# A change to a kernel

A Trainium2 kernel in raw Bass. Each change is traced through the code before it is run; then its result is given, and at the end why.

## The inputs

From the reference program:

~~~python
D_MODEL = 1024
BATCH = 1
SEQ = 1024
DEPTH = 1
D_MIX = D_MODEL
D_SGU = D_MIX // 2
SGU_GROUPS = 4
SGU_GROUP_DIM = D_SGU // SGU_GROUPS
CHUNK = 128
N_HEADS = 8
HEAD_DIM = (D_MIX - D_SGU) // N_HEADS
N_KV_HEADS = 2
GQA_GROUP = N_HEADS // N_KV_HEADS
ROT_DIM = HEAD_DIM // 4
ROPE_THETA = 500000.0
IDX_HEADS = 8
IDX_DIM = 64
TOPK_MAX = 256
Q_BLOCK = 128
D_FF = 4 * D_MODEL
EPS = 1e-6
COL_SIZES = (D_SGU, D_SGU,
             N_HEADS * HEAD_DIM,
             N_KV_HEADS * HEAD_DIM,
             N_KV_HEADS * HEAD_DIM,
             IDX_HEADS * IDX_DIM,
             IDX_DIM,
             IDX_HEADS)
D_IN = sum(COL_SIZES)
_first_inputs = first_inputs
_narrow_inputs = first_inputs
RWKV_WIDTH = D_MODEL // 2
RWKV_HEAD = 64
RWKV_HEADS = RWKV_WIDTH // RWKV_HEAD
DECAY_LORA = 64
AAA_LORA = 64
GATE_LORA = 128
LNX_EPS = 64e-5
DECAY_SCALE = math.exp(-0.5)
SSM_WIDTH = D_MODEL // 2
SSM_GROUP = 16
SSM_GROUPS = SSM_WIDTH // SSM_GROUP
SSM_STATE = 64
def setup_inputs(seed=0):
    out = dict(first_inputs(seed))
    for name, value in second_inputs(seed + 1).items():
        if name != "x":
            out[name + "_2"] = value
    return out
def setup_inputs(seed=0):
    import zlib
    import numpy as np
    out = dict(_drawn_inputs(seed))
    spreads = {}
    factors = {}
    for name, (base, spread) in spreads.items():
        noise = np.random.default_rng([zlib.crc32(name.encode()), seed]).standard_normal(out[name].shape)
        drawn = base * np.exp(spread * noise) if base else spread * noise
        out[name] = __import__('jax').numpy.asarray(drawn.astype(out[name].dtype))
    for name, factor in factors.items():
        out[name] = (out[name] * factor).astype(out[name].dtype)
    return out
~~~

## The kernel

This version passes the check below. Parts that the changes do not touch are left out, as marked.

~~~python
from contextlib import ExitStack, nullcontext
import numpy as np
import concourse.bass as bass
from concourse import mybir
P = 128
S = 1024
D = 1024
HALF = 512
KT = D // P
NT = S // P
D_SGU = 512
HEADS = 8
# ... lines 13 to 70 left out
class Core:
# ... lines 72 to 104 left out
    def sbuf(self, ctx, name, shape, dt=F32):
        n = self.names[name] = self.names.get(name, 0) + 1
# ... lines 107 to 114 left out
    def pair(self, ctx, name, shape):
        return [self.sbuf(ctx, name + part, shape, F32R)[:] for part in ("_high", "_low")]
# ... lines 117 to 145 left out
    def wait(self, n=None):
# ... lines 147 to 150 left out
def split(dve, chain, x, high, low):
# ... lines 152 to 154 left out
    return dve.tensor_tensor(out=low, in0=x, in1=high.bitcast(F32), op=ALU.subtract)
def round_tile(act, K, k, x, high):
    act.activation(high[:, k, :], x[:, k, :], ACT.Copy).then_inc(K.tile_high.sem, 1)
def rest_of_tile(dve, K, high0, k, x, high, low):
    dve.wait_ge(K.tile_high.sem, high0 + k + 1)
    dve.tensor_tensor(out=low[:, k, :], in0=x[:, k, :], in1=high[:, k, :].bitcast(F32), op=ALU.subtract) \
# ... lines 161 to 169 left out
def rms_norm(nc, K, ctx, src, tiles, out, gain, bias=None, add=None, size=None, eps="eps",
             side=None, store=None):
# ... lines 172 to 277 left out
def opening(nc, K, x, of, cos, sin, room, w_val):
# ... lines 279 to 281 left out
    with ExitStack() as ctx:
# ... lines 283 to 285 left out
        part, row, sq = room[:, 0, :], room[0:1, 1, :], room[:, 2:4, :]
# ... lines 287 to 297 left out
        _, after = K.turn_of_ring()
# ... lines 299 to 308 left out
        with nc.Block(no_gpsimd_drain=True) as block:
            @block.sync
            def _(sp):
# ... lines 312 to 314 left out
                for half in range(2):
                    tiles = slice(4 * half, 4 * half + 4)
# ... lines 317 to 327 left out
            def _(pe):
# ... lines 329 to 352 left out
                for t in range(KT):
                    mm = pe.matmul(psum[:, 6, t:t + 1], part[:, t * P:(t + 1) * P], K.const("ones")[:, 0:1],
# ... lines 355 to 368 left out
            def _(dve):
                c = Chain(dve, K.dve_done)
                def add_slab(i):
                    s = by_dve[i]
                    k, to = s % KT, part if s < KT else second
# ... lines 374 to 397 left out
                reduce_angle(dve, c, sin[:], turns, angle, 0.0)
# ... lines 399 to 419 left out
            def _(act):
# ... lines 421 to 439 left out
                act.activation(cos[:], sin[:], ACT.Abs).then_inc(K.act_done.sem, 1)
                act.wait_ge(K.act_done.sem, act0 + 2)
                act.activation(cos[:], cos[:], ACT.Sin, scale=-1.0, bias=quarter[:]).then_inc(K.act_done.sem, 1)
                act.activation(sin[:], sin[:], ACT.Sin).then_inc(K.act_done.sem, 1)
# ... lines 444 to 454 left out
PARTNER = [i + 8 if i % 16 < 8 else i - 8 for i in range(32)]
SCORED = [7, 6, 5, 4, 3, 2]
# ... lines 457 to 464 left out
GROUPS = ((0, 1, 2), (3, 4), (5, 6, 7))
LAST_ROTATED = (8, 9)
TURN = 16
# ... lines 468 to 473 left out
def rotate_and_score(nc, K, x, parts, rot, cos, sin, packed, partner, score, val, w_idx, w_val, bits):
# ... lines 475 to 479 left out
    ahead, after = K.turn_of_ring()
    assert ahead
    steps = [(b, h) for b in SCORED for h in range(HEADS)]
    wide = HEADS * len([b for b in SCORED if b >= 4])
    pairs_by_tile = [sum(n for (t, _), n in PAIRS_BEFORE.items() if t == tile) for tile in range(N)]
    assert 2 * sum(pairs_by_tile) == len(steps)
    with ExitStack() as ctx:
# ... lines 487 to 489 left out
        group_of = {t: g for g, tiles in enumerate(GROUPS) for t in tiles}
# ... lines 491 to 495 left out
        (rows_packed, swapped, times_sin, times_cos, rotated, scores_ready, relu_done, score_added, causal_done) = (
            K.flag(n).sem for n in ("rot_rows_packed", "rot_swapped", "rot_times_sin", "rot_times_cos", "rotated",
# ... lines 498 to 506 left out
        def first_bank(i):
            return 4 + 2 * (i % 2) if i < wide else 4 + i % 4
        def dots(i):
            n = (steps[i][0] + 1) * P
            return two(first_bank(i))[:, 0:n] if i < wide else psum[:, first_bank(i), 0:n]
        def relu(i):
            n = (steps[i][0] + 1) * P
            return rot[:, N - 2 + i % 2, 0:n] if i < wide else rot[:, N - 1, i % 2 * HALF:i % 2 * HALF + n]
        with nc.Block(no_gpsimd_drain=True) as block:
# ... lines 516 to 547 left out
            def _(pe):
                def score_pair(p):
                    if p in (0, 2):
                        wait_unpacked(pe, len(GROUPS[0]) if p == 0 else QI + 4)
                    if p:
                        pe.wait_ge(relu_done, 2 * p if 2 * p <= wide else 2 * p - 2)
                    for i in (2 * p, 2 * p + 1):
                        b, h = steps[i]
                        rows, n = slice((h % 2) * HD, (h % 2 + 1) * HD), (b + 1) * P
# ... lines 557 to 571 left out
                for t in range(N):
# ... lines 573 to 575 left out
                    for k in range(KT):
                        for _ in range(PAIRS_BEFORE.get((t, k), 0)):
                            score_pair(p)
                            p += 1
                        if t == 0:
                            pe.wait_ge(K.tile_split.sem, tile0 + k + 1)
                        at = slice(k * P, (k + 1) * P)
                        for m, (w, v) in enumerate(((w_high, high), (w_high, low), (w_low, high))):
                            for h in range(2):
                                mm = pe.matmul(psum[:, 2 * (t % 2) + h, :], w[:, t % 2, at],
                                               v[:, k, h * HALF:(h + 1) * HALF], start=(k == 0 and m == 0),
                                               stop=(k == KT - 1 and m == 2))
                    mm.then_inc(K.slab_used.sem, 1)
                pe.wait_ge(relu_done, len(steps))
                K.stay_busy(pe, 4, 5)
            @block.scalar
            def _(act):
                def round_w(t):
                    act.wait_ge(K.slab_loaded[t % RING].sem, loaded0[t % RING] + 16 * (t // RING + 1))
                    act.activation(w_high[:, t % 2, :], K.ring[:, t % RING, :], ACT.Copy).then_inc(K.slab_high.sem, 1)
                def make_relu(i):
                    act.wait_ge(scores_ready, i + 1)
                    if i == 0:
                        act.wait_ge(mod_added.sem, mod_added.n + FIRST_BY_RING)
                    elif i == wide:
                        act.wait_ge(score_added, i)
                    elif i >= 2:
                        act.wait_ge(score_added, i - 1)
                    act.activation(relu(i), dots(i), ACT.Relu, scale=HD ** -0.5).then_inc(relu_done, 1)
                round_w(0)
                for k in range(KT):
                    round_tile(act, K, k, x, high)
                round_w(1)
                i = 0
                for t in range(N):
                    for _ in range(2 * pairs_by_tile[t]):
                        make_relu(i)
                        i += 1
                    wait_used(act, t)
                    if t >= N - 2:
                        act.wait_ge(score_added, 2 * sum(pairs_by_tile[:t + 1]))
                    act.activation(rot[:, t, :], two(2 * (t % 2)), ACT.Copy).then_inc(K.acc_free.sem, 1)
                    if t + 2 < N:
                        round_w(t + 2)
            @block.gpsimd
            def _(pool):
                def pack(t):
                    at = 2 * TURN * GROUPS[group_of[t]].index(t)
                    pool.wait_ge(K.acc_free.sem, kept0 + t + 1)
                    if at == 0 and t:
                        wait_unpacked(pool, t)
                    for h in range(2):
                        pool.dma_start(packed[at + h * TURN:at + (h + 1) * TURN, :], rot[h * HD:h * HD + TURN, t, :]) \
                            .then_inc(rows_packed, 16)
                def unpack(g):
                    pool.wait_ge(rotated, g + 1)
                    for n, t in enumerate(GROUPS[g]):
                        for h in range(2):
                            at = 2 * TURN * n + h * TURN
                            pool.dma_start(rot[h * HD:h * HD + TURN, t, :], packed[at:at + TURN, :]).then_inc(unpacked.sem, 16)
                def mask_own(b, fill, wait_for):
                    if wait_for:
                        pool.wait_ge(score_added, wait_for)
                    own = score[:, score_at(b) + b * P:score_at(b + 1)]
                    pool.affine_select(out=own, in_=own, pattern=[[-1, P]], compare_op=ALU.is_ge, fill=fill,
                                       base=0, channel_multiplier=1).then_inc(causal_done, 1)
                for bit in range(31):
                    pool.memset(bits[:, 0, bit:bit + 1], (2 << bit) - 1)
                    pool.memset(bits[:, 1, bit:bit + 1], 1 << bit)
                for g, tiles in enumerate(GROUPS):
                    for t in tiles:
                        pack(t)
                    unpack(g)
                pool.memset(score[:, 0:score_at(2)], 0.0).then_inc(causal_done, 1)
                pool.wait_ge(causal_done, 1)
                for b in (0, 1):
                    mask_own(b, AWAY, 0)
                for a, b in enumerate(SCORED):
                    mask_own(b, FAR, HEADS * (a + 1))
                pool.wait_ge(causal_done, 3 + len(SCORED))
            @block.vector
            def _(dve):
                def split_w(t):
# ... lines 659 to 675 stand in the diff
                    dve.tensor_scalar(w_idx[:, n, :], psum[:, 4 + n % 4, P:P + HEADS], HEADS ** -0.5, None,
                                      op0=ALU.mult).then_inc(values_copied.sem, 1)
                def add_mod(q):
                    n, k = divmod(q, KT)
                    if q < FIRST_BY_RING:
                        slab = slots[q % 4]
                        dve.wait_ge(landed[q % 4].sem, landed0[q % 4] + 16 * (q // 4 + 1))
                    else:
                        m = q - FIRST_BY_RING
                        slab = K.ring[:, 2 + m % 2, :]
                        dve.wait_ge(K.slab_loaded[2 + m % 2].sem, loaded0[2 + m % 2] + 16 * (2 + m // 2 + 1))
                    to, weight = x[:, n, :], K.silu_c[:, k:k + 1]
                    if k == 0:
                        ins = dve.tensor_scalar(to, slab, weight, None, op0=ALU.mult)
                    else:
                        dve.wait_ge(mod_added.sem, mod_added.n + q)
                        ins = dve.scalar_tensor_tensor(out=to, in0=slab, scalar=weight, in1=to, op0=ALU.mult,
                                                       op1=ALU.add)
                    ins.then_inc(mod_added.sem, 1)
                def add_head(i):
                    b, h = steps[i]
                    n = (b + 1) * P
                    to, w = score[:, score_at(b):score_at(b) + n], w_idx[:, b, h:h + 1]
                    dve.wait_ge(relu_done, i + 1)
                    if h == 0:
                        if i == 0:
                            dve.wait_ge(mod_added.sem, mod_added.n + FIRST_BY_RING)
                        ins = dve.tensor_scalar(to, relu(i), w, None, op0=ALU.mult)
                    else:
                        dve.wait_ge(score_added, i)
                        ins = dve.scalar_tensor_tensor(out=to, in0=relu(i), scalar=w, in1=to, op0=ALU.mult, op1=ALU.add)
                    ins.then_inc(score_added, 1)
                split_w(0)
                for k in range(KT):
                    rest_of_tile(dve, K, xhigh0, k, x, high, low)
                    copy_values(k)
                split_w(1)
                dve.wait_ge(K.tile_split.sem, tile0 + KT)
                i = j = 0
                for t in range(N):
                    many = 2 * pairs_by_tile[t]
                    if 1 <= t and t + 1 < N:
                        split_w(t + 1)
                    adds = MOD_ADDED_IN[t] if t < len(MOD_ADDED_IN) else 0
                    for n in range(4):
                        for _ in range(adds // 4 + (n < adds % 4)):
                            add_mod(j)
                            j += 1
# ... lines 724 to 731 stand in the diff
    K.acc_free.n += N
    K.tile_high.n += KT
    for f, many in ((mod_added, LATER), (unpacked, 32 * (N - len(LAST_ROTATED))), (values_made, NT),
                    (values_copied, NT)) + tuple((f, 16 * FIRST_BY_RING // 4) for f in landed):
        f.n += many
    K.tile_split.n += KT
    for t in range(N):
        K.slab_loaded[t % RING].n += 16
    for q in range(FIRST_BY_RING, LATER):
        K.slab_loaded[2 + q % 2].n += 16
GATED_SQUARES, GATED_SUM = (0, 1, 4), 0
def select_and_gate(nc, K, parts, merged, score, bits, rot, found, cos, sin, packed):
    high, low = parts
    zu = merged[:, 0:4, :]
    TILES = len(SCORED)
    NARROW, FOLDS = TILES - 1, 3
    UNFOLDED = (0, 10, 11, 12, 13, 14, 15, 20, 21, 22, 26, 29)
    folded = [i for i in range(31) if i not in UNFOLDED]
    LEFT = (SCORED[NARROW] + 1) * P >> (FOLDS - 1)
    ours, theirs = slice(SIGNED, TILES), slice(0, SIGNED)
    slabs = 2 * RING
    ahead, after = K.turn_of_ring()
    assert ahead
    with ExitStack() as ctx:
        def ints(name, shape):
            return K.sbuf(ctx, name, shape, I32)
        K.sbuf(ctx, "room_of_h_high", [P, 4, S])
        zv = K.sbuf(ctx, "gate_tokens", [P, NT, D_SGU])
        K.sbuf(ctx, "room_of_h_low", [P, 4, S])
        w_high = K.sbuf(ctx, "weight_high", [P, 2, KT * P], F32R)
        w_low = K.sbuf(ctx, "weight_low", [P, 2, KT * P], F32R)
        power = K.sbuf(ctx, "minus_half", [P, 1])
        above = K.sbuf(ctx, "above", [P, 2, S], mybir.dt.uint8)
        signs = K.sbuf(ctx, "signs", [P, SIGNED, S], mybir.dt.bfloat16)
        count = K.sbuf(ctx, "count", [P, TILES])
        below = K.sbuf(ctx, "below_zero", [P, TILES])
        most, side, grow = (K.sbuf(ctx, n, [P, SIGNED]) for n in ("most_less", "side", "to_next"))
        take, sign, test, top = (ints(n, [P, TILES]) for n in ("bit_taken", "sign_bits", "test_bits", "top_bit"))
        step = ints("step_bits", [P, 31, TILES])
        w = K.sbuf(ctx, "w_spatial", [P, 4, P])
        bias = K.sbuf(ctx, "b_spatial", [P, 4, P])
        ms = K.sbuf(ctx, "mean_squares", [P, NT, 4])
        marks = K.sbuf(ctx, "marks", [P, (SCORED[NARROW] + 1) * P])[:]
        partner = K.sbuf(ctx, "rot_partners", [P, S])
        mixed = [rot[:, 2 + m // 2, m % 2 * HALF:(m % 2 + 1) * HALF] for m in range(4)] * 2
        mixed[6:8] = [merged[:, 4, m * HALF:(m + 1) * HALF] for m in range(2)]
        gated_squares = [rot[:, o, :] for o in GATED_SQUARES]
        gated_squared = K.sq_ready
        scrap = mixed[0]
        used0, loaded0, load0 = K.slab_used.n, [f.n for f in K.slab_loaded], K.load_done.n
        pool0, pe0 = K.pool_done.n, K.pe_done.n
        mod_made = K.shared_flag("mod_added")
        (slab_rounded, slab_split, token_ready, token_gelued, gate_gelued, squared, mean_made, power_set, inverted, normed, mask_made,
         mix_ready, mix_biased, test_made, signs_counted, narrow_folded, rows_packed, rotated) = (K.flag(n).sem for n in (
             "gate_slab_rounded", "gate_slab_split", "token_ready", "token_gelued", "gate_gelued", "gate_squared", "gate_mean",
             "minus_half_set", "gate_inverted", "gate_normed", "gate_mask_made", "mix_ready", "mix_biased", "test_made",
             "signs_counted", "narrow_folded", "last_rot_rows_packed", "last_rows_rotated"))
        unpacked, turned_rows = K.shared_flag("rot_last_unpacked"), slice(0, 2 * TURN * len(LAST_ROTATED))
        def half_of(t, part):
            return part[:, t // 2, (t % 2) * HALF:(t % 2 + 1) * HALF]
        with nc.Block(no_gpsimd_drain=True) as block:
            @block.sync
            def _(sp):
                sp.dma_start(w[:], K.dram["w_spatial"]).then_inc(K.load_done.sem, 16)
                sp.dma_start(bias[:], K.dram["b_spatial"].broadcast_to([P, 4, P])).then_inc(K.load_done.sem, 16)
                sp.wait_ge(K.shared_flag("rot_unpacked").sem, K.shared_flag("rot_unpacked").n)
                for n, t in enumerate(LAST_ROTATED):
                    for h in range(2):
                        at, of = (2 * n + h) * TURN, h * HD
                        sp.dma_start(packed[at:at + TURN, :], rot[of:of + TURN, t, :]).then_inc(rows_packed, 16)
                        for u in range(2):
                            sp.dma_start(partner[at + 8 * u:at + 8 * u + 8, :], rot[of + 8 - 8 * u:of + 16 - 8 * u, t, :]) \
                                .then_inc(rows_packed, 16)
                for s in range(RING, slabs):
                    sp.wait_ge(K.slab_used.sem, used0 + s + 1)
                    sp.dma_start(K.ring[:, s % RING, :], K.dram["w_u"][s - RING]) \
                        .then_inc(K.slab_loaded[s % RING].sem, 16)
                prefetch(sp, K, after, used0, slabs)
                sp.wait_ge(rotated, 3)
                for n, t in enumerate(LAST_ROTATED):
                    for h in range(2):
                        at = (2 * n + h) * TURN
                        sp.dma_start(rot[h * HD:h * HD + TURN, t, :], packed[at:at + TURN, :]).then_inc(unpacked.sem, 16)
            @block.tensor
            def _(pe):
                def tokens(n, k, first, last):
                    slot, cols, at = k // 2, slice(k % 2 * D_SGU, (k % 2 + 1) * D_SGU), slice(n * P, (n + 1) * P)
# ... lines 819 to 840 left out
                def gate(t):
# ... lines 842 to 848 left out
                    for k in range(4):
                        at = slice(k * P, (k + 1) * P)
# ... lines 851 to 897 left out
            def _(act):
# ... lines 899 to 939 left out
                for i in range(31):
                    count_signs(i)
                    for n in GELUS.get(i, ()):
# ... lines 943 to 953 left out
            def _(pool):
# ... lines 955 to 964 left out
                def rest_of_slab(slot):
                    pool.wait_ge(slab_rounded, slot + 1)
                    pool.tensor_tensor(out=w_low[:, slot, :], in0=K.ring[:, slot, :], in1=w_high[:, slot, :].bitcast(F32),
                                       op=ALU.subtract).then_inc(slab_split, 1)
                def rest_of_half(t):
                    pool.wait_ge(slab_rounded, 2 + t + 1)
                    pool.tensor_tensor(out=half_of(t, w_low), in0=K.ring[:, t, 0:HALF], in1=half_of(t, w_high).bitcast(F32),
                                       op=ALU.subtract).then_inc(slab_split, 1)
# ... lines 973 to 988 left out
                def rotate_last(part):
                    rows, other = packed[turned_rows, :], partner[turned_rows, :]
                    if part == 0:
                        pool.wait_ge(rows_packed, 6 * 16 * len(LAST_ROTATED))
                        ins = pool.tensor_tensor(out=rows, in0=rows, in1=cos[turned_rows, :], op=ALU.mult)
                    elif part == 1:
                        ins = pool.tensor_tensor(out=other, in0=other, in1=sin[turned_rows, :], op=ALU.mult)
                    else:
                        pool.wait_ge(rotated, 2)
                        ins = pool.tensor_tensor(out=rows, in0=rows, in1=other, op=ALU.subtract)
                    ins.then_inc(rotated, 1)
# ... lines 1000 to 1009 left out
                for i in range(31):
# ... lines 1011 to 1022 left out
                    for n in SCALED.get(i, ()):
                        scale(n)
                    for t in REST.get(i, ()):
                        rest_of_half(t)
                    for m in GATED.get(i, ()):
# ... lines 1028 to 1032 left out
            def _(dve):
# ... lines 1034 to 1100 left out
                wide = [P, 31, TILES]
                c(dve.tensor_tensor(out=step[:], in0=bits[:, 0, :].unsqueeze(2).broadcast_to(wide),
                                    in1=sign[:].unsqueeze(1).broadcast_to(wide), op=ALU.bitwise_and))
                c(dve.tensor_tensor(out=step[:], in0=step[:], in1=bits[:, 1, :].unsqueeze(2).broadcast_to(wide),
# ... lines 1105 to 1108 left out
                for i in range(31):
# ... lines 1110 to 1113 left out
                    for m in BIASED.get(i, ()):
# ... lines 1115 to 1151 left out
def attend(nc, K, rot, val, never, found, out, gated):
# ... lines 1153 to 1170 left out
    with ExitStack() as ctx:
# ... lines 1172 to 1220 left out
        for i in range(len(steps)):
            masked_first.append(max([bank_user.get(bank, -1) + 1 for bank in logit_banks(i)]))
# ... lines 1223 to 1228 left out
        with nc.Block(no_gpsimd_drain=True) as block:
# ... lines 1230 to 1254 left out
            def _(pe):
                def logits(p):
# ... lines 1257 to 1259 left out
                    for lo in range(0, n, HALF):
                        w = min(HALF, n - lo)
                        for i in pair:
# ... lines 1263 to 1265 left out
                            rows = slice((u % 2) * HD, (u % 2 + 1) * HD)
# ... lines 1267 to 1282 left out
                def values(a, part):
                    b = order[a]
                    if part == 0:
# ... lines 1286 to 1290 left out
                    for k in range(part * (b + 1) // 4, (part + 1) * (b + 1) // 4):
# ... lines 1292 to 1295 left out
                    if part == 3:
# ... lines 1297 to 1318 left out
                for p in range(pairs + 5):
# ... lines 1320 to 1329 left out
                    if p == pairs + 1:
                        for part in range(4):
                            values(NT - 1, part)
# ... lines 1333 to 1386 left out
            def _(dve):
# ... lines 1388 to 1390 left out
                def select(j, part):
                    s, n = never[:, score_at(SCORED[j]):score_at(SCORED[j] + 1)], (SCORED[j] + 1) * P
                    found_j, same, at = found[:, j:j + 1].bitcast(F32), equal[:, 0:n], rank[:, 0:n]
                    if part == 0:
                        c(dve.tensor_scalar(above[:, 0:n], s, found_j, None, op0=ALU.is_gt, op1=ALU.add,
                                            accum_out=count[:]))
                    if part == 1:
                        c(dve.tensor_scalar(same, s, found_j, AWAY, op0=ALU.not_equal, op1=ALU.mult))
                    if part == 2:
                        c(dve.tensor_scalar(need[:], count[:], -AWAY, AWAY * TOPK, op0=ALU.mult, op1=ALU.add))
                        c(dve.tensor_tensor_scan(at, away[:].broadcast_to([P, n]), same, 0.0, ALU.add, ALU.subtract))
                    if part == 3:
                        c(dve.scalar_tensor_tensor(out=same, in0=at, scalar=need[:], in1=same, op0=ALU.subtract,
                                                   op1=ALU.min))
                    if part == 4:
# ... lines 1406 to 1468 left out
def mix_and_ffn(nc, K, x_twin, room_twin, hid_twin, weights, x_from, w_up, w_down, gain, bias, first, x_dram, kept, out=None, shared_block=None):
# ... lines 1470 to 1472 left out
    ahead, after = K.turn_of_ring()
    assert ahead
    halves = (slice(0, HALF), slice(HALF, S))
# ... lines 1476 to 1481 left out
    def tiles(buf, i, n=1):
# ... lines 1483 to 1513 left out
    for n, (what, _) in enumerate(steps):
        w_landed.append((w_landed[n - 3] if n >= 3 else 0) + 16 * W_LOADS[what])
        tiles_by.append((tiles_by[-1] if n else 0) + (2 if what == "p65" else 1) * OUTS)
        w_adds_by.append((w_adds_by[-1] if n else 0) + {"p65": 2, "p7": 1, "p3": 1}.get(what, 0))
    made = [0]
    with ExitStack() as ctx:
# ... lines 1520 to 1536 left out
        def term(buf, plain_buf, i):
            low = slice((8 * i + 4) * HALF, (8 * i + 8) * HALF)
# ... lines 1539 to 1580 left out
        h11_relu, relu_done = relus_done, Share(relus_done, PAIRS)
# ... lines 1582 to 1643 left out
        def next_w(n):
            at = slice(n * KT * P, (n + 1) * KT * P)
            return pair_high[:, 0:4 * HALF][:, at], pair_high[:, 4 * HALF:8 * HALF][:, at]
        ahead_of_next = [next_w(n) for n in range(2)] if first else None
        with nc.Block(no_gpsimd_drain=True) if shared_block is None else nullcontext(shared_block) as block:
            @block.sync
            def _(sp):
# ... lines 1651 to 1687 left out
                def load_w(n):
# ... lines 1689 to 1704 left out
                    elif what == "p65":
                        at = slice((u % 2) * HALF, (u % 2 + 1) * HALF)
# ... lines 1707 to 1810 left out
            def _(pe):
                def sum_of(bank, of, begins=True, ends=True):
                    return pe.matmul(psum[:, bank, :], ones, of, start=begins, stop=ends)
                def mix(half, t, inside=None):
# ... lines 1815 to 1818 left out
                    for k in range(KT):
                        if t == 0:
                            wait(pe, pair_split, half * KT + k + 1)
                        at = slice(k * P, (k + 1) * P)
# ... lines 1823 to 2334 left out
            def _(dve):
                def rest(high, low, of):
                    return dve.tensor_tensor(out=low, in0=of, in1=plain(high), op=ALU.subtract)
# ... lines 2338 to 2405 left out
                def rest_of_first_h(k):
# ... lines 2407 to 2409 left out
                    if bias is None:
                        ins = dve.tensor_tensor(out=low, in0=of, in1=high, op=ALU.subtract)
                    else:
                        ins = dve.scalar_tensor_tensor(out=low, in0=of, scalar=bias(k), in1=high, op0=ALU.add, op1=ALU.subtract)
# ... lines 2414 to 2416 left out
                def wide(at):
                    return at.rearrange("p (t f) -> p t f", f=HALF)
                def make_term(of, a, b, sign=None):
                    if sign is None:
                        ins = dve.tensor_tensor(out=wide(of[2]), in0=a, in1=b, op=ALU.subtract)
                    else:
                        ins = dve.scalar_tensor_tensor(out=wide(of[2]), in0=a, scalar=-1.0, in1=b, op0=ALU.mult, op1=ALU.subtract)
# ... lines 2424 to 2454 left out
                def hidden_terms(i):
# ... lines 2456 to 2460 left out
                    dve.tensor_tensor(out=slots[:, 0:2, :], in0=slots[:, 3:5, :],
                                      in1=h12[i % 2].rearrange("p (s f) -> p s f", s=1).to_broadcast([P, 2, HALF]),
                                      op=ALU.subtract).then_inc(t_hid.sem, 1)
                    wait(dve, t_hid, 3 * i + 1)
                    dve.scalar_tensor_tensor(out=tiles(of, 2), in0=tiles(of, 1), scalar=-1.0, in1=tiles(of, 3), op0=ALU.mult,
                                             op1=ALU.subtract).then_inc(t_hid.sem, 1)
                    wait(dve, t_hid, 3 * i + 2)
                    wait(dve, h21_made, i + 1)
                    dve.scalar_tensor_tensor(out=tiles(of, 5), in0=tiles(of, 2), scalar=-1.0, in1=tiles(of, 6), op0=ALU.mult,
                                             op1=ALU.subtract).then_inc(t_hid.sem, 1)
# ... lines 2471 to 2504 left out
                def add_second(h, t, count):
                    add_scaled(h, t, output_of(h, t), 40, count, tmp_down, root_o_down, ALU.add if t < OUTS else ALU.subtract)
# ... lines 2507 to 2554 left out
                for m in range(PAIRS + 1):
# ... lines 2556 to 2572 left out
                    if m == 10:
# ... lines 2574 to 2580 left out
                        make_term(t2, wide(t1[2]), quarter(1, 1), -1.0)
                    if m == 11:
                        wait(dve, t_made, 2)
                        make_term(t4, wide(t2[2]), quarter(0, 1), -1.0)
                        wait(dve, t_rounded, 1)
                        dve.tensor_tensor(out=wide(b22[1]), in0=quarter(1, 1), in1=plain(wide(b22[0])), op=ALU.subtract) \
# ... lines 2587 to 2617 left out
                for n in range(STEPS):
# ... lines 2619 to 2627 left out
                    if n == 40:
                        for t in range(OUTS):
# ... lines 2630 to 2632 left out
                            else:
                                add_output(residual(1, OUTS + t), residual(1, OUTS + t), OUTS + t, ALU.subtract)
# ... lines 2635 to 2651 left out
                    if not first and 42 <= n < 46:
                        wait(dve, c_added, OUTS + n - 42 + 1)
                        add_early(1, OUTS + n - 42, tiles(y21, n - 42), 2 * OUTS + n - 42 + 1, ALU.subtract)
# ... lines 2655 to 2706 left out
                else:
                    for t in range(OUTS):
                        wait(dve, tile_ended, tiles_by[STEPS - 2] + t + 1)
                        add_output(residual(0, OUTS + t), residual(0, OUTS + t), t, ALU.subtract)
# ... lines 2711 to 2751 left out
def shift_and_features(nc, K, h, parts, parts_dram, decay_dram, gate_dram, mag, s5_dram, w_ahead, block):
# ... lines 2753 to 2762 left out
    ahead, after = K.turn_of_ring()
# ... lines 2764 to 2779 left out
    ACT_EVENTS += ["dt", "sin", "cos", "half", "exp_small"]
# ... lines 2781 to 2783 left out
    with ExitStack() as ctx:
# ... lines 2785 to 2795 left out
        M, B = SSM_TILES, BLOCK
        dt, are, small, em, theta, turns, cos, sin, half, t0, t1, nr, ar, ai, rden, cr, ci = (
# ... lines 2798 to 2819 left out
        def lag_rows(g, s):
            at = ((g + s) % 2) * HD
            return slice(at, at + 16)
        def lag_columns(s):
            at = s // 2 % 4 * P
            return slice(at, at + P)
# ... lines 2826 to 2829 left out
        def wide(x, n):
# ... lines 2831 to 2836 left out
        def of_heads(odd):
            return slice(odd * HD, (odd + 1) * HD)
# ... lines 2839 to 2845 left out
        def at(g):
            return slice(g * HALF, (g + 1) * HALF)
# ... lines 2848 to 2861 left out
        with nullcontext():
            @block.vector
            def _(dve):
# ... lines 2865 to 2879 left out
                def rates_and_run(j, g):
# ... lines 2881 to 2892 left out
                    done(("before", j, g), dve.tensor_tensor(out=tmp[:, g, :], in0=run[:, g, :], in1=rate[:, g, :],
                                                             op=ALU.subtract))
# ... lines 2895 to 2931 left out
                def small_angles():
# ... lines 2933 to 2936 left out
                    reduce_angle(dve, c, sin[:], turns[:], theta[:], 0.0)
# ... lines 2938 to 2948 left out
                def coefficients():
# ... lines 2950 to 2959 left out
                    c(dve.tensor_tensor(out=ai[:], in0=mag[:], in1=sin[:], op=ALU.mult))
# ... lines 2961 to 2966 left out
                    for o, x, y, op in ((cr, are[:], a_im, ALU.add), (ci, a_im, are[:], ALU.subtract)):
# ... lines 2968 to 2971 left out
                def decay_powers():
# ... lines 2973 to 2978 left out
                    for n in (2, 4, 8):
# ... lines 2980 to 2982 left out
                        c(dve.tensor_tensor(out=pw[:, 0, :, n], in0=t0[:], in1=t1[:], op=ALU.subtract))
                        c(dve.scalar_tensor_tensor(out=pw[:, 1, :, n], in0=pr, scalar=2.0, in1=pi, op0=ALU.mult,
                                                   op1=ALU.mult))
                        if n < 8:
                            more = n - 1
                            nr_, ni_ = wide(pw[:, 0, :, n], more), wide(pw[:, 1, :, n], more)
                            er, ei = pw[:, 0, :, 1:n], pw[:, 1, :, 1:n]
                            for o, x, y, op in ((0, er, ei, ALU.subtract), (1, ei, er, ALU.add)):
# ... lines 2991 to 2994 left out
                def inputs_scaled():
                    dve.wait_ge(K.load_done.sem, s5_load0 + 16 * LOADS)
                    for o, x, y, op in ((b1, b_re, b_im, ALU.subtract), (b2, b_im, b_re, ALU.add)):
                        c(dve.tensor_tensor(out=o, in0=x, in1=wide(cr[:], 16), op=ALU.mult))
                        c(dve.tensor_tensor(out=t16, in0=y, in1=wide(ci[:], 16), op=ALU.mult))
# ... lines 3000 to 3004 left out
                def inputs_to_state(o):
# ... lines 3006 to 3009 left out
                    x, y, op = ((b1, b2, ALU.subtract), (b2, b1, ALU.add))[o]
# ... lines 3011 to 3014 left out
                def state_to_outputs(o):
                    if o == 0:
                        c(dve.tensor_scalar(c_im[:], c_im[:], -1.0, None, op0=ALU.mult))
                    x, y, op = ((c_re, c_im, ALU.add), (c_im, c_re, ALU.subtract))[o]
# ... lines 3019 to 3030 left out
                def phase_powers():
                    c(dve.tensor_copy(power[:, 0, 0, :], cos[:]))
                    c(dve.tensor_copy(power[:, 1, 0, :], sin[:]))
                    for m in range(1, 10):
# ... lines 3035 to 3037 left out
                        c(dve.tensor_tensor(out=power[:, 0, m, :], in0=t0[:], in1=t1[:], op=ALU.subtract))
# ... lines 3039 to 3044 left out
                def more_phases(m, parts_of=(0, 1)):
                    n = 1 << m
                    pc, ps = wide(power[:, 0, m + 3, :], n), wide(power[:, 1, m + 3, :], n)
                    er, ei = table[:, 0, :, 0:n], table[:, 1, :, 0:n]
                    part = product.rearrange("p s m c -> p (s m c)")[:, 0:M * n].rearrange("p (s n) -> p s n", n=n)
                    for o in parts_of:
                        x, y, op = ((er, ei, ALU.subtract), (ei, er, ALU.add))[o]
                        c(dve.tensor_tensor(out=table[:, o, :, n:2 * n], in0=x, in1=pc, op=ALU.mult))
                        c(dve.tensor_tensor(out=part, in0=y, in1=ps, op=ALU.mult))
                        c(dve.tensor_tensor(out=table[:, o, :, n:2 * n], in0=table[:, o, :, n:2 * n],
                                            in1=part, op=op))
# ... lines 3056 to 3112 left out
            def _(sp):
# ... lines 3114 to 3150 left out
                def load_state_space():
                    sp.wait_ge(act_sem, act_at["a", WT - 1, 1])
                    for to, name in ((b_re, "b_re"), (b_im, "b_im"), (c_re, "c_re"), (c_im, "c_im")):
                        for g in range(2):
                            rows = slice(g * HD, (g + 1) * HD)
# ... lines 3156 to 3215 left out
            def _(pe):
                c = Chain(pe, K.pe_done)
                def product(n, inside=None):
# ... lines 3219 to 3223 left out
                    for k in range(KT):
                        if k == KT // 2 and inside:
                            inside()
                        cols = slice(k * P, (k + 1) * P)
# ... lines 3228 to 3232 left out
                def part_of_half(n, g, k):
                    cols = slice(k * P, (k + 1) * P)
# ... lines 3235 to 3254 left out
                def rates(j, g):
                    cols = slice(j * P, (j + 1) * P)
# ... lines 3257 to 3321 left out
            def _(act):
# ... lines 3323 to 3361 left out
                    act.wait_ge(dve_sem, dve_at["before", j, g])
# ... lines 3363 to 3378 left out
                def angles():
                    act.wait_ge(dve_sem, made["angles"])
                    for name, x in (("sin", sin), ("cos", cos), ("half", half)):
# ... lines 3382 to 3392 left out
                for n in range(N):
# ... lines 3394 to 3400 left out
                    if n in (22, 23):
                        copy_stage(n - 22, (win_turned, n - 21), (slice(0, P),))
# ... lines 3403 to 3439 left out
def proj_slot(n, part):
    return 2 - 2 * (n % 2) + part
def rwkv_chunks(nc, K, parts_dram, con, decay, y, bonus, gate, room, more_room, u_tokens, u_dram, block, w_parts):
    H, LEVELS = HEADS, 4
    TURNS = 4
    with ExitStack() as ctx:
# ... lines 3446 to 3490 left out
        ROWS = (slice(0, HD), slice(HD, P))
# ... lines 3492 to 3504 left out
        def tokens(n):
            return slice(n * P, (n + 1) * P)
        def chunk(c):
            return slice(c * CH, (c + 1) * CH)
# ... lines 3509 to 3515 left out
        with nullcontext():
# ... lines 3517 to 3533 left out
            def _(pe):
# ... lines 3535 to 3540 left out
                def scores(n, jj):
# ... lines 3542 to 3557 left out
                    for jp in range(2):
                        j = 2 * jj + jp
                        for c in range(2):
                            for odd in range(2):
                                cols = slice(jp * 256 + c * P, jp * 256 + (c + 1) * P)
# ... lines 3563 to 3598 left out
                def turn_ends(n):
                    pe.wait_ge(low_masked, n + 1)
                    for c in range(2):
                        for j in range(WT):
                            mm = pe.transpose(psum[:, 6 + c, j * P:(j + 1) * P], pair(n, slice(0, P), BETA_END, j, c),
# ... lines 3604 to 3642 left out
                def wide(rows, bank):
                    return lambda k, odd, j: psum[rows(k, odd), 2 * (j // 2) + bank(k, odd), j % 2 * P:(j % 2 + 1) * P]
                def solve_first(n):
                    pe.wait_ge(tt_made, (LEVELS + 1) * (n + 1))
                    pe.wait_ge(bv_copied, n + 1)
                    products = by_quadrant(wide(lambda k, odd: ROWS[k], lambda k, odd: odd),
# ... lines 3649 to 3654 left out
                def solve_across(n):
                    pe.wait_ge(off_made, n + 1)
                    pe.wait_ge(x0_copied, 2 * n + 1)
                    products = by_quadrant(wide(lambda k, odd: ROWS[odd], lambda k, odd: k),
# ... lines 3659 to 3663 left out
                def solve_last(n):
                    pe.wait_ge(x1_made, 2 * n + 1)
                    products = by_quadrant(wide(lambda k, odd: ROWS[k], lambda k, odd: odd),
# ... lines 3667 to 3890 left out
            def _(dve):
# ... lines 3892 to 3928 left out
                def make_x1(n):
                    for q in range(2):
                        at = slice(2 * q, 2 * q + 2)
# ... lines 3932 to 4087 left out
def u2_tokens(nc, K, parts, room, con, decay, decay_dram, block):
    high, low = parts
    used0, loaded0 = K.slab_used.n, [f.n for f in K.slab_loaded]
    ahead, after = K.turn_of_ring()
    assert ahead and WT == RING
    with ExitStack() as ctx:
# ... lines 4094 to 4103 left out
        with nullcontext():
            @block.sync
            def _(sp):
# ... lines 4107 to 4110 left out
                for half, rows in enumerate((slice(0, HD), slice(HD, P))):
# ... lines 4112 to 4120 left out
            def _(dve):
# ... lines 4122 to 4126 left out
                for i, k in enumerate(reversed(range(KT))):
                    at = slice(k * P, (k + 1) * P)
# ... lines 4129 to 4131 left out
                    dve.tensor_tensor(out=w_low[:, :, at], in0=x, in1=w_high[:, :, at].bitcast(F32),
                                      op=ALU.subtract).then_inc(K.slab_split.sem, 1)
# ... lines 4134 to 4137 left out
            def _(pe):
                for i, k in enumerate(reversed(range(KT))):
                    pe.wait_ge(K.slab_split.sem, split0 + i + 1)
                    at = slice(k * P, (k + 1) * P)
                    for m in range(BLOCK):
# ... lines 4143 to 4145 left out
                        for part, (x, w) in enumerate(((high, w_high), (high, w_low), (low, w_high))):
                            mm = pe.matmul(K.psum[:, m, :], x[:, k, j:S:BLOCK], w[:, :, at],
                                           start=(i == 0 and part == 0), stop=(i == KT - 1 and part == 2))
# ... lines 4149 to 4169 left out
def ssm_steps(nc, K, s5, u, places):
# ... lines 4171 to 4202 left out
    def state_inputs(pe, four):
# ... lines 4204 to 4206 left out
        for o in range(2):
            for i in range(4):
                for g in range(2):
                    rows = slice(g * HD, (g + 1) * HD)
# ... lines 4211 to 4216 left out
    def turn_inputs(c, four):
        dve = c.eng
        tiles = slice(4 * four, 4 * four + 4)
# ... lines 4220 to 4229 left out
        for o, op in ((0, ALU.add), (1, ALU.subtract)):
# ... lines 4231 to 4240 left out
    def turn_states(c, four):
        dve = c.eng
        tiles = slice(4 * four, 4 * four + 4)
# ... lines 4244 to 4251 left out
        for o, (out, op) in enumerate(((x_re, ALU.subtract), (x_im, ALU.add))):
# ... lines 4253 to 4258 left out
def rwkv_output(nc, K, out, y, parts, w_parts, g_a, gate_dram, s5, s5_dram, u_dram, last_tile, ssm, block):
# ... lines 4260 to 4267 left out
    ahead, after = K.turn_of_ring()
# ... lines 4269 to 4273 left out
    with nullcontext():
# ... lines 4275 to 4295 left out
        with nullcontext():
# ... lines 4297 to 4389 left out
            def _(dve):
# ... lines 4391 to 4395 left out
                def rest_of_y(g, k):
                    wait_rounded(dve, g, k)
                    dve.tensor_tensor(out=low(g, k), in0=source(g, k), in1=high(g, k).bitcast(F32), op=ALU.subtract) \
# ... lines 4399 to 4440 left out
def ssm_blocks(nc, K, s5, ssm, y, block):
# ... lines 4442 to 4444 left out
    with ExitStack() as ctx:
# ... lines 4446 to 4453 left out
        with nullcontext():
# ... lines 4455 to 4464 left out
            def _(pe):
# ... lines 4466 to 4475 left out
                def add_states(four):
                    if four == 0:
                        pe.wait_ge(q_landed.sem, q_landed.n + 16)
                    for o in range(2):
                        pe.wait_ge(K.dve_done.sem, at["states", four, o])
                        for g in range(2):
                            rows = slice(g * HD, (g + 1) * HD)
# ... lines 4483 to 4539 left out
def combine(nc, K, ya, yb, ys, gate, gate_dram, last_four, block):
# ... lines 4541 to 4549 left out
    ahead, after = K.turn_of_ring()
# ... lines 4551 to 4555 left out
    with ExitStack() as ctx:
# ... lines 4557 to 4565 left out
        with nullcontext():
# ... lines 4567 to 4646 left out
            def _(dve):
# ... lines 4648 to 4669 left out
                for n in range(LAST):
# ... lines 4671 to 4674 left out
                    else:
                        dve.wait_ge(K.acc_free.sem, accfree0 + n + 1)
                        mix(n // 2, slice(0, S), n // 2 + 1).then_inc(K.posted.sem, 1)
                dve.wait_ge(half_passed, 1)
                mix(KT - 1, slice(0, HALF), KT)
                dve.wait_ge(K.acc_free.sem, accfree0 + N)
                mix(KT - 1, slice(HALF, S), KT + 1).then_inc(K.posted.sem, 1)
# ... lines 4682 to 4686 left out
def build(nc, dram):
    with ExitStack() as ctx:
# ... lines 4689 to 4699 left out
        with ExitStack() as proj:
# ... lines 4701 to 4706 left out
            with ExitStack() as angles:
                cos, sin, packed = (K.sbuf(angles, name, [P, S]) for name in ("cos", "sin", "rot_rows"))
                with ExitStack() as inner:
                    parts = K.pair(inner, "h", [P, KT, S])
                    w_val = score[:, 0:KT * 136].rearrange("p (k f) -> p k f", k=KT)
                    opening(nc, K, merged, x_t, cos, sin, rot, w_val)
                    rotate_and_score(nc, K, merged, parts, rot, cos, sin, packed, score[:, 0:S], score, val, w_idx, w_val, bits)
                select_and_gate(nc, K, parts, merged, score, bits, rot, found, cos, sin, packed)
# ... lines 4715 to 4742 left out
        with ExitStack() as sm:
            y = K.sbuf(sm, "y", [P, WT, S])
            with ExitStack() as rw:
                M = SSM_TILES
# ... lines 4747 to 4894 left out
~~~

## The check

Each version is built for the chip and then run in the instruction-level simulator with its race detector on. The run must end, and the outputs must be finite and agree with the reference within bounds. A version can fail by a data race, a semaphore race, a deadlock, NaN or inf, wrong values, a read of memory that it has not written, or a refusal by the build. The simulator fills memory that was never written with NaN and refuses most reads of bytes that still belong to an earlier tile.

## Change 1, to the kernel above

~~~diff
--- before.py
+++ after.py
@@ -659,17 +659,30 @@
                     dve.wait_ge(K.slab_high.sem, high0 + t + 1)
                     dve.tensor_tensor(out=w_low[:, t % 2, :], in0=K.ring[:, t % RING, :],
                                       in1=w_high[:, t % 2, :].bitcast(F32), op=ALU.subtract).then_inc(K.slab_split.sem, 1)
-                def rotate(g):
-                    tiles = GROUPS[g]
-                    rows, other = slice(0, 2 * TURN * len(tiles)), partner
-                    dve.wait_ge(rows_packed, 32 * (tiles[-1] + 1))
-                    dve.stream_shuffle(other[rows], packed[rows, :], PARTNER).then_inc(swapped, 1)
+                def group_rows(g):
+                    return slice(0, 2 * TURN * len(GROUPS[g]))
+                def swap_partners(g):
+                    rows = group_rows(g)
+                    dve.wait_ge(rows_packed, 32 * (GROUPS[g][-1] + 1))
+                    dve.stream_shuffle(partner[rows], packed[rows, :], PARTNER).then_inc(swapped, 1)
+                def times_cosine(g):
+                    rows = group_rows(g)
                     dve.wait_ge(swapped, g + 1)
                     dve.tensor_tensor(out=packed[rows, :], in0=packed[rows, :], in1=cos[rows, :], op=ALU.mult).then_inc(times_cos, 1)
-                    dve.tensor_tensor(out=other[rows], in0=other[rows], in1=sin[rows, :], op=ALU.mult).then_inc(times_sin, 1)
+                def times_sine(g):
+                    rows = group_rows(g)
+                    dve.wait_ge(swapped, g + 1)
+                    dve.tensor_tensor(out=partner[rows], in0=partner[rows], in1=sin[rows, :], op=ALU.mult).then_inc(times_sin, 1)
+                def join_rotated(g):
+                    rows = group_rows(g)
                     dve.wait_ge(times_cos, g + 1)
                     dve.wait_ge(times_sin, g + 1)
-                    dve.tensor_tensor(out=packed[rows, :], in0=packed[rows, :], in1=other[rows], op=ALU.subtract).then_inc(rotated, 1)
+                    dve.tensor_tensor(out=packed[rows, :], in0=packed[rows, :], in1=partner[rows], op=ALU.subtract).then_inc(rotated, 1)
+                def rotate(g):
+                    for part in (swap_partners, times_cosine, times_sine, join_rotated):
+                        part(g)
+                LAST_GROUP = len(GROUPS) - 1
+                between_heads = {(8, 1): swap_partners, (8, 2): times_cosine, (8, 3): times_sine, (9, 0): join_rotated}
                 def copy_values(n):
                     dve.wait_ge(values_made.sem, values_made.n + n + 1)
                     dve.tensor_copy(val[:, n, :], psum[:, 4 + n % 4, 0:P])
@@ -724,8 +737,10 @@
                         for _ in range(many // 4 + (n < many % 4)):
                             add_head(i)
                             i += 1
-                        if n == 1 and t - 1 in (2, 4, 7):
+                        if n == 1 and t - 1 in (2, 4):
                             rotate(group_of[t - 1])
+                        if (t, n) in between_heads:
+                            between_heads[t, n](LAST_GROUP)
     K.slab_used.n += N
     K.slab_high.n += N
     K.slab_split.n += N
~~~

### Trace

1. The diff by hunks.
   - Hunk 1 splits `rotate(g)` into `swap_partners`, `times_cosine`, `times_sine` and `join_rotated`. It touches `packed`, `partner`, `cos`, `sin` and the semaphores `rows_packed`, `swapped`, `times_cos`, `times_sin`, `rotated`. A new `dve.wait_ge(swapped, g + 1)` stands in `times_sine`. `rotate` becomes a loop over the four parts, and `between_heads` is a table with keys (8,1), (8,2), (8,3), (9,0).
   - Hunk 2 drops 7 from the tuple `(2, 4, 7)` and calls `between_heads[t, n](LAST_GROUP)` in the loop over `t` and `n`.

2. Does the loop reach all four keys? `for t in range(N)` and `for n in range(4)` surround the calls. `LAST_ROTATED = (8, 9)` and `unpacked` counts `32 * (N - len(LAST_ROTATED))`. GROUPS covers tiles 0 to 7, eight tiles, and the two last ones are 8 and 9, so N is 10 if these are the last two. ACT copies `rot[:, t, :]` for t in range(N), and `relu` uses `rot[:, N - 2 ...]` and `rot[:, N - 1 ...]`. `MOD_ADDED_IN[t] if t < len(...)` puts no bound on t. With N = 10, t = 8 and t = 9 both run, and all four parts run once, in the order swap, cos, sin, join.

3. Order on the queue before the change: t - 1 = 7 gives t = 8, n = 1, so `rotate(2)` ran whole after the heads of (8,1). After it, swap sits at (8,1), cos at (8,2), sin at (8,3), join at (9,0). The first part stands where the old one stood; the other three move later.

4. Values of the semaphores for g = 2. `GROUPS[2][-1]` is 7, so `rows_packed` must reach 32 * 8 = 256. Each `pack` gives 2 × 16 = 32, so eight packs give 256, the full total and no intermediate value. `swapped` goes 1, 2, 3; the wait is for 3. `times_cos` and `times_sin` are waited at 3, `rotated` becomes 3. For g = 0 and 1 the loop in `rotate` gives the old order with one more wait, already met. Each semaphore has one DVE producer, so no other increment can meet a wait.

5. Read after write in the new form. `times_cosine` writes `packed`, which `stream_shuffle` reads: it waits for `swapped`. `times_sine` reads and writes `partner`, which the shuffle wrote: it waits too. `join_rotated` waits for both products. Every dependency inside the group keeps its wait, whatever stands between the parts.

6. Do the instructions now in between touch `packed`, `partner`, `cos` or `sin`? Those after (8,1) on DVE are `add_mod` and `add_head`. `add_head` writes `score` at `score_at(b)` and reads `relu(i)` in `rot[:, N-2]` or `rot[:, N-1]`, with `w_idx`. `add_mod` writes `x[:, n, :]` and reads `slots` or the ring. `split_w(9)` at t = 8 precedes n = 0. Is `partner` inside `score`? The caller passes `score[:, 0:S]` as `partner`. `score` therefore shares its first S = 1024 columns with the partner rows.

7. Which scores lie in columns 0 to 1023? `pool.memset(score[:, 0:score_at(2)], 0.0)` writes the region of tiles 0 and 1. If `score_at(b)` is the sum of lower tiles' widths, as `own = score[:, score_at(b) + b * P:score_at(b + 1)]` shows with width (b + 1) * P, then score_at(0) = 0, score_at(1) = 128, score_at(2) = 384, score_at(3) = 768, score_at(4) = 1280. Tile 2 takes 384 to 767 and tile 3 takes 768 to 1279. So `add_head` for b = 3 or b = 2 writes inside `partner`.

8. When do the heads of b = 3 begin? SCORED is [7, 6, 5, 4, 3, 2], 8 heads each, 48 steps. b = 3 begins at i = 32 (`wide` = 8 × 4 = 32) and b = 2 at i = 40. The assertion `2 * sum(pairs_by_tile) == len(steps)` puts all 48 in the loop over t, and `many` heads at each t are spread over four n. `PAIRS_BEFORE` is left out. Do any i ≥ 32 come before (9,0) ends?

9. Bounds from printed lines. ACT copies into `rot[:, 8, :]` and `rot[:, 9, :]` at t ≥ N - 2, after `score_added` reaches `2 * sum(pairs_by_tile[:t + 1])`. `relu(i)` uses `rot[:, N - 2 + i % 2]` while wide, and `rot[:, N - 1]` for i ≥ 32. At t = 8 the copy overwrites `rot[:, 8]`, so from t = 9 on a relu may not use `rot[:, N - 2]`, else it would destroy tile 8's product. So heads at t = 9 must all be narrow, i ≥ 32, if there are any; that layout of `relu` by `i < wide` is what allows it. Sixteen narrow heads must fall somewhere; before t = 8, n = 2 they would have met the old `rotate(2)` only if their writes preceded it, where partner's shuffle would overwrite tile 3's scores.

10. In the passing code the old rotation at (8,1) wrote `partner` over columns 0 to 1023 on rows 0 to 95. Scores of b = 3 written before that would have been ruined, so every i ≥ 32 came after (8,1)'s rotation. Thus heads remaining after (8,1) include all 16 narrow ones, i = 32 to 47, in (8,2), (8,3) and t = 9's n = 0 to 3. The heads at (9,0) come before join in the same n: `add_head` loops first, then `between_heads`.

11. Does a narrow head fall at (9,0) or earlier? If t = 9 has `many` heads, n = 0 gets `many // 4 + (0 < many % 4)`, at least one. By step 9 those are narrow. If all 16 were at t = 9, (9,0) gets four: i = 32 to 35. If t = 9 has fewer, narrow heads fall at (8,2) and (8,3), even earlier. Either way i = 32 precedes join.

12. What would i = 32 do? `h == 0`, so `dve.tensor_scalar(to, relu(i), w...)` writes `score[:, 768:1280]`, of which 768 to 1023 lie in `partner`. Heads 33 to 35 add onto it. Then `join_rotated` reads `partner[rows]` with 256 columns of scores in place of the sine products. This holds if `score_at` counts from column 0 by tiles in ascending order.

13. Is that order of `score_at` sure? The memset of `score[:, 0:score_at(2)]` for tiles 0 and 1 with `own` masks for b in (0, 1) and `never[:, score_at(b):score_at(b + 1)]` of length (b + 1) * P fix it: widths 128, 256, 384, 512. The partner rows do end inside tile 3.

14. Would it be a race first? All accesses are on DVE; the write at i = 32 follows `times_sine` in the queue. The head waits for `relu_done`, not for `times_sin`, and the Trainium skill's Vector page says a same-engine read after write is not safe without a semaphore; a write after a write has similar exposure. If i = 32 stands next to `times_sine`, no wait of the printed lines covers its completion. However `join` does wait for `times_sin` but not for `score_added` of the last head, so `partner` columns 768 to 1023 are read straight after the head's write with no wait on it: a read that nothing orders with head 35's write. Earlier heads are covered by the chain in `add_head`, `dve.wait_ge(score_added, i)`.

15. Would the detector count it? The code waits on same-engine semaphores everywhere, as `times_cosine` does for `swapped`, which suggests that unguarded same-engine pairs are refused. Against it stands DVE's in-order queue: in that reading the run ends with finite, wrong rotated rows.

16. Remaining places: Pool's `unpack(2)` waits for `rotated` ≥ 3, later than before; its memset of `score[:, 0:384]` follows and so stays after join's issue. In `rotate_and_score`, PE and ACT do not wait on `unpacked` of group 2: `wait_unpacked` for pairs 0 and 2 asks for at most QI + 4 tiles; deadlock is not seen.

17. Forecast: the overlap of `partner` with tile 3's scores is the fault. The unwaited read in `join_rotated` of bytes the preceding head writes makes an unordered access, met before any comparison; wrong values come second.

Verdict before the run: it fails with a data race (chance of passing: 12 in 100).

### Result

The version failed with a data race.

~~~text
RaceCondition: Single-core race (core 0)
WRITE(score) without proper synchronization with prior op WRITE(score) which is DVE instruction #150, but this WRITE is only synchronized with DVE instructions through #149.
Prior Instruction I-1713 : DVE TensorTensor wait:S[rot_swapped]>=3 out=[dt.float32@score_set:[[4608, 96], [1, 1024]]] in=[dt.float32@score_set:[[4608, 96], [1, 1024]], dt.float32@sin_set:[[1024, 96], [1, 1024]]] op=AluOpType.mult  update:S[rot_times_sin]++1
Current Instruction I-1715 : DVE TensorScalarPtr wait:S[relu_done]>=33 out=[dt.float32@score_set+768:[[4608, 128], [1, 512]]] in=[dt.float32@q_k_qi_ki_set+9216:[[10240, 128], [1, 512]], dt.float32@w_idx_set+24:[[64, 128], [1, 1]]] op0=AluOpType.mult reverse0=False op1=AluOpType.bypass reverse1=False apply_transpose=False is_tensor_scalar_addr=False is_scalar_tensor_tensor=False is_tensor_tensor_scan=False negate_second_output=False  update:S[score_added]++1
~~~

## Trying a fix

Steps 12 and 14 found it: I-1715, head 32, writes `score` from column 768; I-1713, `times_sine`, is DVE #150, and `relu_done` >= 33 reaches only #149. The repair tried here places `join_rotated` before head 32 and makes that head wait for `rotated`, keeping the four parts spread.

~~~diff
--- before.py
+++ after.py
@@ -714,4 +714,6 @@
                         if i == 0:
                             dve.wait_ge(mod_added.sem, mod_added.n + FIRST_BY_RING)
+                        if i == wide:
+                            dve.wait_ge(rotated, len(GROUPS))
                         ins = dve.tensor_scalar(to, relu(i), w, None, op0=ALU.mult)
                     else:
@@ -735,4 +737,6 @@
                             add_mod(j)
                             j += 1
+                        if (t, n) in between_heads:
+                            between_heads[t, n](LAST_GROUP)
                         for _ in range(many // 4 + (n < many % 4)):
                             add_head(i)
@@ -740,6 +744,4 @@
                         if n == 1 and t - 1 in (2, 4):
                             rotate(group_of[t - 1])
-                        if (t, n) in between_heads:
-                            between_heads[t, n](LAST_GROUP)
     K.slab_used.n += N
     K.slab_high.n += N
~~~

The join now precedes the heads of (9, 0), and head 32 waits for `rotated` >= 3, so it follows the sine product and the join's read of `partner`. The new wait could deadlock only if a narrow head came before (9, 0); the message, with #149 and #150 adjacent, makes that unlikely. The swap moves before the heads of (8, 1), where its packed rows depend on no later head. A left-out dependency is the remaining risk. Chance of passing: 88 in 100.

The patched version passed the check.

The run confirms that the moved call and the new wait together end the race; neither was tested alone, and the patched version was not run on a chip. The patch cures the fault: `join_rotated` has used `partner` before head 32 writes there. The four parts keep their spread. The swap now stands before the heads of (8, 1), so those heads come after its wait on `rows_packed`.

## Why change 1 failed

The deciding rule, that queue order alone does not synchronize two DVE writes, comes from the message. Before the change the whole of `rotate(2)` preceded head 31, and `make_relu(32)` waits for the `score_added` of head 31, so head 32 was ordered after all four parts. The place of head 31 is read from the message: it is #149, the last DVE instruction that `relu_done` >= 33 covers, and it stands directly before `times_sine`. Change 1 moved `times_sine` behind head 31 and the join behind head 35, so head 32's wait no longer covers either.

A chip would be harmed by the code's own order (not run): the late join would subtract scores in place of sine products in those columns, even with perfect ordering.

The trace in hindsight. The trace's forecast of a data race was right. Steps 7 and 12 decided it: `score_at(3)` = 768 and head 32 inside `partner`. Step 17 is false in ranking "The unwaited read in `join_rotated`" first: the first reported pair is two writes, which step 14 raised only conditionally ("If i = 32 stands next to"). By the code, the read after head 35 is a second fault; the patched version lacks it, since its join precedes head 32.

The message settles three inferences: N = 10 (step 2; 9216 = 9 × 1024, `rot[:, 9]`), the offset 768, and step 15's doubt whether same-engine pairs count. Step 11's alternative falls away: head 32 runs after (8, 3)'s `times_sine`. Step 4's "one DVE producer" does not hold for `rows_packed`, which the DMAs of Pool's `pack` raise; its count of 256 still stands. `PAIRS_BEFORE` and `wait_unpacked` (steps 8, 16) are left out.

To carry over. When a multi-step computation in borrowed scratch is spread between other instructions, compute which columns the owner writes and when. Place the last use of the scratch before the owner's first overlapping write, and see that a wait, direct or through a chain of others, orders that write after it, even on the same engine.
